# A change to a kernel

A Trainium2 kernel in raw Bass. Each change is traced through the code before it is run; then its result is given, and at the end why.

## The inputs

From the reference program:

~~~python
D_MODEL = 1024
BATCH = 1
SEQ = 512
DEPTH = 1
GRID_W = 64
CTX_LEN = 256
GLA_HEADS = 4
GLA_DK = 64
GLA_DV = 128
GLA_KEY = GLA_HEADS * GLA_DK
GLA_VAL = GLA_HEADS * GLA_DV
GLA_RANK = 16
GLA_CHUNK = 64
GATE_NORMALIZER = 16.0
POOL_WINDOWS = (2, 4, 8, 16)
POOL_GROUPS = 4
POOL_CH = 128
POOL_WIDTH = POOL_GROUPS * POOL_CH
N_BRANCHES = 2
N_EXPERTS = 16
D_EXPERT = 1024
EC_CAPACITY = 2
EPS = 1e-6
CTX_COLS = (GLA_KEY, GLA_VAL, GLA_RANK, GLA_RANK)
N_CTX_COLS = GLA_KEY + GLA_VAL + 2 * GLA_RANK
ALL_COLS = (N_CTX_COLS, GLA_KEY, GLA_VAL, POOL_WIDTH, N_BRANCHES * D_MODEL)
D_IN = N_CTX_COLS + GLA_KEY + GLA_VAL + POOL_WIDTH + N_BRANCHES * D_MODEL
DEPTH_2 = 2
HEAD_DIM = 64
ROPE_THETA = 10000.0
NORM_EPS = 1e-6
QUERY_BLOCK = 128
N_MEM = 256
SWA_HEADS = 8
SWA_KV_HEADS = 2
SWA_WINDOW = 128
NSA_HEADS = 8
NSA_KV_GROUPS = 2
NSA_CMP_BLOCK = 32
NSA_CMP_STRIDE = 16
NSA_SEL_BLOCK = 64
NSA_N_SEL = 16
NSA_WINDOW = 512
NSA_FORCE_BONUS = 1e4
MLA_HEADS = 8
N_BRANCH = 3
def setup_inputs(seed=0):
    out = dict(first_inputs(seed))
    for name, value in second_inputs(seed + 1).items():
        if name != "x":
            out[name + "_2"] = value
    return out
def setup_inputs(seed=0):
    import zlib
    import numpy as np
    out = dict(_drawn_inputs(seed))
    spreads = {}
    factors = {'ctx': 2.72,
     'c_ctx': 3.761,
     'norm1_g': 6.382,
     'norm2_g': 7.023,
     'b_decay': 6.935,
     'gla_norm_g': 8.0,
     'swa_sinks_2': 5.187,
     'nsa_pe_k_2': 8.0,
     'nsa_pe_v_2': 2.712,
     'mla_q_norm_2': 4.65,
     'mla_kv_norm_2': 2.802,
     'norm_xattn_2': 3.425}
    for name, (base, spread) in spreads.items():
        noise = np.random.default_rng([zlib.crc32(name.encode()), seed]).standard_normal(out[name].shape)
        drawn = base * np.exp(spread * noise) if base else spread * noise
        out[name] = jnp.asarray(drawn.astype(out[name].dtype))
    for name, factor in factors.items():
        out[name] = (out[name] * factor).astype(out[name].dtype)
    return out
~~~

## The kernel

This version passes the check below. Parts that the changes do not touch are left out, as marked.

~~~python
from contextlib import ExitStack
import concourse.bass as bass
from concourse import mybir
import numpy as np
F32 = mybir.dt.float32
I32 = mybir.dt.int32
U32 = mybir.dt.uint32
ALU = mybir.AluOpType
ACT = mybir.ActivationFunctionType
AX = mybir.AxisListType
P = 128
T, D, CTX, MEM = 512, 1024, 256, 256
KD, TT = D // P, T // P
# ... lines 14 to 16 left out
E, CAP, FE = 16, 2 * T // 16, 1024
LAYERS = 2
HEADS, HD = 8, 64
# ... lines 20 to 22 left out
NFF = FF // P
# ... lines 24 to 26 left out
SLOT = 8
# ... lines 28 to 35 left out
FF_SLOT = (TILES_LAYER - NFF * 16 - 4 * 48) // SLOT
def slots_of(tiles):
    return -(-tiles // SLOT)
SLOTS_ONE, SLOTS_EXPERT, SLOTS_LAYER = slots_of(TILES_ONE), TILES_EXPERT // SLOT, slots_of(TILES_LAYER)
SLOTS_MEM = TILES_MEM // SLOT
LAYER_AT = [SLOTS_ONE + E * SLOTS_EXPERT, SLOTS_ONE + E * SLOTS_EXPERT + SLOTS_LAYER - SLOTS_MEM]
SLOTS = LAYER_AT[1] + SLOTS_LAYER
MORE = 6
def ring_places():
# ... lines 45 to 48 left out
    place += [order[i % RING] for i in range(SLOTS - LAYER_AT[0])]
    last, before, count, used = {}, [], [], {}
# ... lines 51 to 56 left out
PLACE, BEFORE, LANDINGS = ring_places()
# ... lines 58 to 63 left out
ONE, N_ONE = numbered([
    ("ada", 1), ("adaT", 1), ("pool", 4), ("k", 4), ("r", 2), ("z0", 2), ("q", 2), ("v", 6), ("poolw", 4), ("t0", 2),
    ("z1", 2), ("pm0", 2), ("pm1", 2), ("t1", 2), ("z2", 2), ("pm2", 2), ("pm3", 2), ("t2", 2),
# ... lines 67 to 72 stand in the diff
LATE_AT = [[]] + [LATE[0:4]] + [LATE[4 + 3 * j:7 + 3 * j] for j in range(4)] + [[], []]
LAYS = [numbered([(name, n) for name, n in [
    ("a_fm", 5), ("v", 4),
    ("kcvc", 2), ("b_f0", 2), ("b_f1", 2), ("b_f2", 2),
# ... lines 77 to 80 left out
LAY_SHIFT = [-(LAY_BASE[l] + LAYS[l][0]["b_f2"]) % 3 for l in range(LAYERS)]
# ... lines 82 to 84 left out
LAY_FIXED = {LAYS[0][0]["v"] + 1: 6, LAYS[0][0]["v"] + 2: 7, LAYS[0][0]["v"] + 3: 6, LAYS[0][0]["b_f2"] + 1: 7}
# ... lines 86 to 100 left out
def columns(parts):
    at, n = {}, 0
    for name, width in parts:
        at[name] = (n, width)
        n += width
    return at, n
# ... lines 107 to 128 left out
    add = np.full((TT, P, CB), MASKED / 10, np.float32)
# ... lines 130 to 157 left out
def two_blocks(nc, stream, xT_d, ctxT_d, memT_d, pos_d, cst_d, cs1_d, cse_d, inv_d, pr1_d, pr2_d, out_d):
    ctx = ExitStack()
    with ctx:
# ... lines 161 to 175 left out
        bank = ctx.enter_context(nc.psum_tensor("bank", [P, 8, 512], F32))
# ... lines 177 to 206 left out
        mixT = carve(2048, "p (m t) -> p m t", m=4)
# ... lines 208 to 239 left out
        def slot_tile(p):
            return ring[:, p, :] if p < RING else more[:, p - RING, :]
        where[0] = 0
        cosT, sinT, cosM, sinM = [carve(T) for _ in range(4)]
        pr2 = carve(N_PR2)
        Q = carve(4096, "p (m t) -> p m t", m=8)
# ... lines 246 to 255 left out
        turn1 = carve(T)
        turn2 = carve(T)
        rot = carve(2 * T, "p (b n) -> p b n", b=2)
# ... lines 259 to 298 left out
        hq = h[:, :, :].rearrange("p (u k) (v t) -> p u k v t", u=2, v=2)
# ... lines 300 to 327 left out
        made1, taken1 = sem("made1"), sem("taken1")
        made2, taken2 = sem("made2"), sem("taken2")
# ... lines 330 to 372 left out
        rot_made = sem("rot_made")
# ... lines 374 to 385 left out
        mprod_made, mpart_taken, msnap_made = sem("mprod_made"), sem("mpart_taken"), sem("msnap_made")
        msum_made, mhead_made, mtail_made = sem("msum_made"), sem("mhead_made"), sem("mtail_made")
# ... lines 388 to 390 left out
        class Numbers:
            def __init__(self, first, made_sem, taken_sem, base, shift=0, fixed=None):
                self.first, self.made_sem, self.taken_sem = first, made_sem, taken_sem
                self.base, self.shift, self.fixed = base, shift, fixed or {}
            def no(self, name, t=0):
                return self.first[name] + t
            def bank(self, n):
                return bank[:, self.fixed.get(n, BANK0 + (self.base + n + self.shift) % BANKS), :]
            def wait_made(self, eng, n):
                eng.wait_ge(self.made_sem, self.base + n + 1)
            def wait_taken(self, eng, n):
                eng.wait_ge(self.taken_sem, self.base + n + 1)
# ... lines 403 to 464 left out
        SECTION = [[u for u in UNITS if u["sec"] == s] for s in range(4)]
# ... lines 466 to 468 left out
        def _(sp):
# ... lines 470 to 481 left out
            for s in range(SLOTS):
                if BEFORE[s] is not None:
                    wait_free(BEFORE[s])
                elif s >= RING:
                    sp.wait_ge(made1, ONE["out"] + 1)
                sp.dma_start(slot_tile(PLACE[s]), stream[s]).then_inc(landed[PLACE[s]], 16)
        @block.tensor
        def _(pe):
            class Weights:
# ... lines 491 to 493 left out
                def tile(self, n=1):
                    s = self.pos // SLOT
                    assert (self.pos + n - 1) // SLOT == s
                    if s == self.seen:
                        pe.wait_ge(landed[PLACE[s]], 16 * LANDINGS[s])
                        self.seen += 1
                    a = slot_tile(PLACE[s])[:, (self.pos % SLOT) * P:(self.pos % SLOT + n) * P]
                    self.pos += n
                    return a
                def need(self, s):
                    while self.seen <= s:
                        pe.wait_ge(landed[PLACE[self.seen]], 16 * LANDINGS[self.seen])
                        self.seen += 1
                def done(self):
                    if self.held:
                        return
                    n = self.pos // SLOT - self.back
                    self.back += n
                    self.owed += n
# ... lines 513 to 518 left out
            def mm(out, lhsT, rhs, start, stop, loose=False, free=True):
                ins = pe.matmul(out, lhsT, rhs, start=start, stop=stop, skip_group_check=loose)
                if W.owed and free and not stop:
                    ins.then_inc(slot_read, W.owed)
                    W.owed = 0
                return ins
# ... lines 525 to 528 left out
            def gemm(n, rhs, nk, width=T, m=P, normed=None):
                b = begin(n)
                for k in range(nk):
                    if normed is not None:
                        pe.wait_ge(normed[0], normed[1] + k + 1)
                    ins = mm(b[0:m, 0:width], W.tile(), rhs(k), k == 0, k == nk - 1)
                ins.then_inc(N[0].made_sem, 1)
                W.done()
            def token_part(n, quads, lhs, ks, width):
                for k in ks:
                    ins = mm(N[0].bank(n)[:, 0:width], lhs(k), quads[k][:, 0:width], k == 0, k == len(quads) - 1)
                if ks[-1] == len(quads) - 1:
                    ins.then_inc(N[0].made_sem, 1)
            def gemm_tok(n0, lhs, count, nk, width):
                quads = [W.tile(4) for _ in range(nk)]
                for m in range(count):
                    b = begin(n0 + m)
                    for k in range(nk):
                        ins = mm(b[:, 0:width], lhs(k, m), quads[k][:, 0:width], k == 0, k == nk - 1)
                    ins.then_inc(N[0].made_sem, 1)
                W.done()
            def ms_sum(key, width=T):
# ... lines 551 to 555 left out
                mm(bank[:, MS_BANK, 0:width], c_("ones"), sq[:, 0, 0:width], True, False, free=False)
                pe.wait_ge(squared, sq0 + nk)
                mm(bank[:, MS_BANK, 0:width], c_("ones"), sq[:, 1, 0:width], False, True).then_inc(ms_made, 1)
            def product(b, lhs, rhs, count, first, told, after=None):
                for k in range(count):
                    ins = mm(b[:, 0:H2], lhs(k), rhs(k), first and k == 0, k == count - 1, loose=True)
# ... lines 562 to 567 stand in the diff
                    q = 12 * l + 4 * b + i
                    assert W.pos == s0 * SLOT
                    if l and b == 2 and i == 2:
# ... lines 571 to 573 left out
                    W.need(s0)
                    tiles = lambda f, u: (lambda k: slot_tile(PLACE[s0 + f])[:, P * (4 * u + k):P * (4 * u + k + 1)])
                    otiles = lambda f, u: (lambda k: slot_tile(PLACE[s0 + 2])
# ... lines 577 to 585 stand in the diff
                        pe.wait_ge(mpart_taken, 11 * (q - 1) + 10)
                    product(bank[:, 1, :], sums(1), lambda k: xfold[1][:, k, :], 4, True, mprod_made)
                    product(bank[:, 2, :], sums(0), lambda k: xfold[0][:, k, :], 4, True, mprod_made)
                    if i == 0:
                        pe.wait_ge(o_out, l * 16 + 4 * b + 4)
                    W.need(s0 + 2)
                    product(bank[:, 5, :], otiles(0, 0), lambda k: oq[:, 0, k, 0, :], 2, True, mprod_made)
# ... lines 593 to 595 left out
                    product(bank[:, 3, :], osums(1), lambda k: ofold[:, 1, k, :], 2, True, mprod_made)
                    product(bank[:, 6, :], osums(0), lambda k: ofold[:, 0, k, :], 2, True, mprod_made)
                    pe.wait_ge(msnap_made, 2 * q + 1)
                    product(bank[:, 0, :], tiles(0, 1), lambda k: hq[:, 1, k, 0, :], 4, False, mprod_made)
                    pe.wait_ge(msum_made, 3 * q + 2)
                    pe.wait_ge(mpart_taken, 11 * q + 1)
                    product(bank[:, 1, :], sums(2), lambda k: xfold[2][:, k, :], 4, False, mprod_made)
                    pe.wait_ge(msum_made, 3 * q + 3)
                    W.pos += SLOT
                    W.done()
                    pe.wait_ge(mpart_taken, 11 * q + 2)
                    product(bank[:, 2, :], sums(3), lambda k: hq[:, 1, k, 1, :], 4, False, mprod_made)
                    pe.wait_ge(msnap_made, 2 * q + 2)
                    product(bank[:, 5, :], otiles(0, 1), lambda k: oq[:, 1, k, 0, :], 2, False, mprod_made)
                    pe.wait_ge(mpart_taken, 11 * q + 3)
                    product(bank[:, 3, :], osums(2), lambda k: ofold[:, 2, k, :], 2, False, mprod_made)
                    pe.wait_ge(mpart_taken, 11 * q + 4)
                    product(bank[:, 6, :], osums(3), lambda k: oq[:, 1, k, 1, :], 2, False, mprod_made)
                    pe.wait_ge(mpart_taken, 11 * q + 5)
                    product(bank[:, 1, :], tiles(1, 1), lambda k: xfold[3][:, k, :], 4, False, mprod_made)
                    pe.wait_ge(mpart_taken, 11 * q + 8)
                    product(bank[:, 3, :], otiles(1, 1), lambda k: ofold[:, 3, k, :], 2, False, mprod_made)
                    W.pos += 2 * SLOT
                    W.done()
            def out_round(l, r):
                s0 = LAYER_AT[l] + OUT_SLOT + 4 * r
                q = 2 * l + r
                assert W.pos == s0 * SLOT
                W.need(s0 + 3)
                tiles = lambda f, g, u: (lambda k: slot_tile(PLACE[s0 + 2 * f + g])[:, P * (4 * u + k):P * (4 * u + k + 1)])
# ... lines 626 to 659 left out
            def gate_up_pair(l, p):
                s0 = FF_AT[l] + 4 + 4 * p
# ... lines 662 to 664 left out
                tiles = lambda f, g, u: (lambda k: slot_tile(PLACE[s0 + 2 * f + g])[:, P * (4 * u + k):P * (4 * u + k + 1)])
# ... lines 666 to 694 left out
                for g in range(2):
                    pe.wait_ge(part_taken, 11 * q + 3 + g)
                    product(bank[:, 4 + g, :], sums(3, g), lambda k: hq[:, 1, k, 1, :], 4, False, prod_made)
                for g in range(2):
                    pe.wait_ge(part_taken, 11 * q + 6 + g)
                    product(bank[:, 2 + g, :], tiles(1, g, 1), lambda k: hfold[:, 3, k, :], 4, False, prod_made)
                W.pos += 2 * SLOT
                W.done()
            def down_pair(l, p):
                s0 = FF_AT[l] + 2 * NFF + 6 * p
                q = l * 4 + p
                assert W.pos == s0 * SLOT
                W.need(s0 + 2)
                tiles = lambda half, u: (lambda i: slot_tile(PLACE[s0 + 3 * half + i // 4])
# ... lines 709 to 715 left out
                product(bank[:, 0, :], tiles(0, 0), lambda f: act_q[:, f, 0, 0, :], HF, True, down_made)
# ... lines 717 to 720 left out
                product(bank[:, 1, :], tiles(0, 1), lambda f: act_q[:, f, 1, 0, :], HF, True, down_made)
# ... lines 722 to 724 left out
                W.need(s0 + 5)
                W.pos += 3 * SLOT
                W.done()
                if q:
                    pe.wait_ge(down_taken, 7 * (q - 1) + 7)
                product(bank[:, 2, :], sums(1), fold(1), HF, True, down_made)
                product(bank[:, 3, :], sums(0), fold(0), HF, True, down_made)
                pe.wait_ge(down_taken, 7 * q + 3)
                product(bank[:, 2, :], sums(2), fold(2), HF, False, down_made)
                pe.wait_ge(down_taken, 7 * q + 4)
                product(bank[:, 3, :], sums(3), lambda f: act_q[:, f, 1, 1, :], HF, False, down_made)
                pe.wait_ge(down_taken, 7 * q + 5)
                def read(f):
                    if f % 4 == 3 or f == HF - 1:
# ... lines 739 to 745 stand in the diff
                for j in range(4):
                    ins = mm(b[32 * j:32 * j + 32, :], c2[:, k, :], W.tile(4), k == 0, k == KD - 1, loose=True)
                return ins
            ada_bank = begin(n1("ada"))
            def first_sums(i, width):
                for k in range(KD):
                    pe.wait_ge(x_squared, KD * i + k + 1)
                    mm(bank[:, 3 + i, 0:width], c_("ones"), sq[:, k % 2, 0:width], k == 0, k == KD - 1, free=False
                       ).then_inc(x_summed, 1)
            for k in range(KD):
                ins = ada_step(ada_bank, k)
                if k < KD - 1:
                    W.done()
# ... lines 759 to 761 left out
            ins.then_inc(made1, 1)
            W.done()
# ... lines 764 to 768 left out
            ins.then_inc(made1, 1)
            xh = lambda k: h[:, k, :]
            ch = lambda k: hc[:, k, :]
            for g in range(4):
                gemm(n1("pool", g), xh, KD, normed=(h_made, 0) if g == 0 else None)
            pe.wait_ge(h_made, 2 * KD)
            def gemm2(n):
                ws = [W.tile() for _ in range(KD)]
                for i, (src, w) in enumerate(((xh, T), (ch, CTX))):
                    b = begin(n + i)
                    for k in range(KD):
                        ins = mm(b[:, 0:w], ws[k], src(k), k == 0, k == KD - 1)
                    ins.then_inc(made1, 1)
                W.done()
# ... lines 783 to 786 left out
            def decay_in(d):
                for i, (o, w) in enumerate(((CTX, T), (0, CTX))):
                    b = begin(n1(f"z{d}", i))
                    mm(b[:, 0:w], pr1[:, wuo + P * d:wuo + P * (d + 1)], rbuf[:, o:o + w], True, True
                       ).then_inc(made1, 1)
            def keys_turned(d):
                pe.wait_ge(kd_made, d + 1)
                for i, (a, b_) in enumerate(((0, 4), (4, 6))):
# ... lines 795 to 797 left out
                    ins.then_inc(made1, 1)
            def pool_merge(t):
                gemm(n1(f"pm{t}", 0), xh, KD)
                gemm(n1(f"pm{t}", 1), lambda k: mixT[:, k, :], 4)
            N[0].wait_taken(pe, n1("r", 1))
            decay_in(0)
            gemm(n1("q", 0), xh, KD)
            gemm(n1("q", 1), xh, KD)
            quads = [W.tile(4) for _ in range(KD)]
            for m in range(6):
                b = begin(n1("v", m))
                for k in range(KD):
                    lhs = hc[:, k, P * m:P * m + P] if m < 2 else h[:, k, P * (m - 2):P * (m - 1)]
                    ins = mm(b, lhs, quads[k], k == 0, k == KD - 1)
                ins.then_inc(made1, 1)
            W.done()
            pwo = PR1["poolw"][0]
            for g in range(4):
                b = begin(n1("poolw", g))
                pe.wait_ge(pooled, g + 1)
                mm(b, pr1[:, pwo + P * g:pwo + P * (g + 1)], pT[:, g, :], True, True).then_inc(made1, 1)
            keys_turned(0)
            N[0].wait_taken(pe, n1("poolw", 3))
            for d in range(1, 4):
                decay_in(d)
                pool_merge(2 * d - 2)
# ... lines 824 to 829 stand in the diff
                    c = i if dr == 0 else (3 - i if i < 4 else 15 - i)
                    r = slice(64 * (c % 2), 64 * (c % 2) + 64)
                    for hh in range(4):
                        half = slice(64 * (hh % 2), 64 * (hh % 2) + 64)
                        ins = mm(b[half, P * (hh // 2):P * (hh // 2) + P],
# ... lines 835 to 842 stand in the diff
                hh, m = u // 4, u % 4
                pe.wait_ge(masked, u + 1)
                for dr in range(2):
                    ins = mm(bank[:, hh, P * m:P * (m + 1)], vall[:, 2 + m, P * hh:P * (hh + 1)], pmask[:, u % 2, dr, :],
# ... lines 847 to 849 left out
                for dr in range(2):
                    for c in (2 * m, 2 * m + 1):
                        i = 4 + c if dr == 0 else 11 - c
                        ins = mm(bank[:, hh, CHUNK * c:CHUNK * (c + 1)], SS[r, 2 * dr + hh // 2, i, :],
# ... lines 854 to 857 left out
            def head_sum(hh):
# ... lines 859 to 861 left out
                mm(bank[:, MS_BANK, :], c_("ones"), osq[:, hh, :], True, True).then_inc(o_summed, 1)
            for u in range(17):
                if u < 16:
# ... lines 865 to 867 left out
                    for dr in range(2):
                        d = 2 * dr + hh // 2
                        ins = mm(b[:, P * dr:P * (dr + 1)], km[r, d, P * m:P * (m + 1)], qm[r, d, P * m:P * (m + 1)],
                                 True, True, loose=True)
# ... lines 872 to 878 stand in the diff
            gemm(n1("pm7", 0), xh, KD)
            head_sum(3)
            gemm(n1("pm7", 1), lambda k: mixT[:, k, :], 4)
            for t in range(8):
                for i, k in LATE_AT[t]:
                    ins = ada_step(bank[:, 4 - i, :], k)
                    if k < KD - 1:
                        W.done()
                    else:
                        ins.then_inc(late_made, 1)
                        W.done()
# ... lines 890 to 896 left out
                gemm(n1("merge", 2 * t), xh, KD)
                if t == 0:
                    pe.wait_ge(o_made, 4)
                gemm(n1("merge", 2 * t + 1), lambda k: oT[:, k, :], 4)
            N[0].wait_taken(pe, n1("merge", 15))
            for t in range(8):
                if t == 3:
                    ms_sum(("m", 0), MEM)
                gemm(n1("out", t), lambda k: y[:, k, :], KD)
            ms_sum("rms_2")
            pe.wait_ge(h_made, 3 * KD)
            for j in range(4):
                for k in range(KD):
                    ins = mm(bank[:, j, 0:MEM], W.tile(), mem0[:, k, :], k == 0, k == KD - 1)
                ins.then_inc(kv_made, 1)
                W.done()
            pe.wait_ge(h_made, 4 * KD)
            for m in range(TT):
                for half in range(2):
# ... lines 916 to 918 left out
                    ins.then_inc(made1, 1)
# ... lines 920 to 925 left out
            ins.then_inc(made1, 1)
# ... lines 927 to 930 left out
            ins.then_inc(made1, 1)
# ... lines 932 to 942 left out
            ins.then_inc(made1, 1)
# ... lines 944 to 972 left out
            def square_sum(t):
                pe.wait_ge(both_squared, t + 1)
                mm(bank[:, 0, :], c_("ones"), sq[:, t % 2, :], t == 0, t == KD - 1, free=False).then_inc(both_summed, 1)
            def both(b, lhs, told):
                for k in range(8):
# ... lines 978 to 980 left out
                    ins.then_inc(slot_read if k < 7 else told, 1)
# ... lines 982 to 1017 left out
            for l in range(LAYERS):
                N[0] = Numbers(LAYS[l][0], made2, taken2, LAY_BASE[l], LAY_SHIFT[l], LAY_FIXED)
                no = N[0].no
                ub = l * N_UNITS
                def attend(sec, ready=None, values=None, behind=None):
                    us = SECTION[sec]
                    for s in range(len(us) + 3):
                        if s < len(us):
                            u = us[s]
                            n = ub + u["n"]
                            if ready is not None:
                                ready(s)
                            if n >= 2:
                                pe.wait_ge(exped, n - 1)
                            for side, cols, q, k, start, stop in u["s"]:
                                ins = mm(bank[:, 2 * (n % 2) + side, cols], q, k, start, stop, loose=True)
                            ins.then_inc(scored, 1)
                        if 2 <= s <= len(us) + 1:
                            u = us[s - 2]
                            n = ub + u["n"]
                            pe.wait_ge(scaled, n + 1)
                            if n >= 1:
                                pe.wait_ge(turned_out, n)
                            for side in range(2):
                                for b in range(u["nb"]):
                                    ins = pe.transpose(bank[:, 4 + side, P * b:P * b + P],
                                                       probs[:, n % 3, side, P * b:P * b + P], c_("ident"))
                            ins.then_inc(turned, 1)
                        if s >= 3:
                            u = us[s - 3]
                            n = ub + u["n"]
                            og = l * 16 + u["og"]
                            pe.wait_ge(turned_out, n + 1)
                            if values is not None:
                                values(s - 3)
                            if og >= 2:
                                pe.wait_ge(o_out, og - 1)
                            for part, cols, v, side, block_, start, stop in u["pv"]:
                                ins = mm(bank[part, 6 + og % 2, cols], v, probsT[:, n % 2, side, block_],
                                         start, stop, loose=True)
# ... lines 1058 to 1063 stand in the diff
                    if l and j == 0:
                        ms_sum(("mix", l))
                pe.wait_ge(h_made, hb + KD)
                begin(no("v"))
                v_quads = [W.tile(4) for _ in range(KD)]
                def v_tile(i, ks):
                    m = 3 - i
                    token_part(no("v", i), v_quads, lambda k: h[:, k, P * m:P * m + P], ks, 408)
                def v_behind(s):
# ... lines 1073 to 1079 left out
                    if s == 9:
                        W.done()
# ... lines 1082 to 1086 left out
                attend(0, values=v_values, behind=v_behind)
                merge(l, 0)
                pe.wait_ge(mpart_taken, 11 * (12 * l + 3) + 9)
                gemm(no("kcvc", 0), xh, KD)
                gemm(no("kcvc", 1), xh, KD)
                for j in range(2):
                    gemm(no("b_f0", j), xh, KD)
                b = bank[:, 0, :]
                pe.wait_ge(blocks_made, l + 1)
                for m in range(16):
                    w = W.tile()
                    for i, r in enumerate((slice(0, 64), slice(64, P))):
                        ins = mm(b[r, 0:2 * NCMP], w[:, r], cmpb[i][:, m, :, :], m == 0, m == 15, loose=True)
                ins.then_inc(hid_made, 1)
                W.done()
                for j in range(2):
                    gemm(no("b_f1", j), xh, KD)
                pe.wait_ge(cmp_silu, l + 1)
                for g, r in enumerate((slice(0, 64), slice(64, P))):
                    ins = mm(bank[r, 1, 0:CB], p2("w2k")[0:64, 0:64], cmp_hid[0:64, g, :], True, True, loose=True)
# ... lines 1107 to 1113 left out
                def b_ready(s):
                    if s in (0, 2):
                        N[0].wait_taken(pe, no("b_f1", s // 2))
                    if s == 2:
                        N[0].wait_taken(pe, no("b_f2", 0))
                    if s == 6:
                        N[0].wait_taken(pe, no("b_f2", 1))
# ... lines 1121 to 1181 left out
                if l:
                    pe.wait_ge(h_made, hb + 2 * KD)
                    for j in range(4):
                        gemm(no("xk", j), lambda k: hm[:, k, :], KD, MEM)
# ... lines 1186 to 1188 left out
                for j in range(4):
                    gemm(no("xq", j), lambda k: xg[:, k, :], KD, normed=(xx_made, 8 * l) if j == 0 else None)
# ... lines 1191 to 1195 left out
                attend(3)
                pe.wait_ge(o_out, l * 16 + 16)
                for t in range(8):
                    gemm(no("xo", t), lambda k: OT[:, k, :], 4)
                gemm(no("gu", 0), lambda k: y[:, k, :], KD, normed=(xg_made, l * 16 + KD))
                ms_sum(("f", l))
                gemm(no("gu", 1), lambda k: y[:, k, :], KD)
                gemm(no("gu", 2), xh, KD, normed=(h_made, hb + (1 + l) * KD))
                gemm(no("gu", 3), xh, KD)
# ... lines 1205 to 1208 left out
                W.align(LAYER_AT[1] if l == 0 else SLOTS)
            ms_sum("final")
        @block.scalar
        def _(act):
# ... lines 1213 to 1215 left out
            def norm_squares(key, src, width=T, ready=None, tiles=None):
                i, sq0, add0, nk = NORMS[key]
                for k in range(nk) if tiles is None else tiles:
# ... lines 1219 to 1223 left out
            def norm_root(key, slot_, features, width=T):
                i = NORMS[key][0]
                act.wait_ge(ms_made, i + 1)
                act.activation(rstd[:, slot_, 0:width], bank[:, MS_BANK, 0:width], ACT.Ln, bias=c_("eps"),
                               scale=1.0 / features)
# ... lines 1229 to 1235 stand in the diff
            act.activation(gboth, gboth, ACT.Ln)
            act.drain()
            act.activation(gboth, gboth, ACT.Exp, scale=0.5).then_inc(gain_made, 1)
# ... lines 1239 to 1286 left out
            N.wait_taken(act, n1("pm6", 1))
# ... lines 1288 to 1365 left out
            for l in range(LAYERS):
                N = Numbers(LAYS[l][0], made2, taken2, LAY_BASE[l], LAY_SHIFT[l], LAY_FIXED)
                no = N.no
                ub = l * N_UNITS
                def attend(sec, between=None):
                    us = SECTION[sec]
                    for s in range(len(us) + 3):
                        if s < len(us):
                            u = us[s]
                            n = ub + u["n"]
                            act.wait_ge(biased, n + 1)
                            if u["kind"] == "cmp":
                                p = probs[:, n % 3, :, 0:4 * CB]
                                act.activation(p, p, ACT.Exp).then_inc(exped, 1)
                            else:
                                if n >= 3:
                                    act.wait_ge(turned, n - 2)
                                w = u["nk"] + (u["sink"] is not None)
                                for side in range(2):
                                    ins = act.activation(probs[:, n % 3, side, 0:w], bank[:, 2 * (n % 2) + side, 0:w],
                                                         ACT.Exp, bias=nbias[:, n % 4, side:side + 1],
                                                         accum_out=den[:, n % 4, side:side + 1])
                                ins.then_inc(exped, 1)
                        if 1 <= s <= len(us):
                            u = us[s - 1]
                            n = ub + u["n"]
                            act.wait_ge(turned, n + 1)
                            if n >= 2:
                                act.wait_ge(pv_made, n - 1)
                            act.activation(probsT[:, n % 2, :, 0:P * u["nb"]], bank[:, 4:6, 0:P * u["nb"]], ACT.Copy
                                           ).then_inc(turned_out, 1)
                        if s >= 3 and us[s - 3]["end"]:
                            u = us[s - 3]
                            qt = u["qt"]
                            act.wait_ge(pv_made, ub + u["n"] + 1)
                            act.activation(OT[:, :, P * qt:P * qt + P],
                                           bank[:, 6 + u["og"] % 2, :].rearrange("p (k t) -> p k t", k=4), ACT.Copy
                                           ).then_inc(o_out, 1)
                        if between is not None:
                            between(s)
                if l:
                    act.wait_ge(x_made, l * KD + 1)
# ... lines 1408 to 1414 stand in the diff
                        N.wait_taken(act, no(*ROTATED[at - 2]))
# ... lines 1416 to 1422 stand in the diff
                        for g, made, freed in ((0, 1, 10), (1, 4, 11)):
                            act.wait_ge(mprod_made, 14 * q + made)
                            if q:
                                act.wait_ge(mpart_taken, 11 * (q - 1) + freed)
                            act.activation(first2[:, g, :], bank[:, (0, 5)[g], 0:H2], ACT.Copy).then_inc(msnap_made, 1)
                        act.wait_ge(mprod_made, 14 * q + 7)
                        act.activation(gate4[:, 0:H2], bank[:, 0, 0:H2], ACT.Sigmoid).then_inc(mhead_made, 1)
# ... lines 1430 to 1433 left out
                for j in range(5):
                    rotated("a_fm", j, range(4))
                    if l == 0 and j:
                        norm_squares("rms_f1", lambda k: x[:, k, :], tiles=((0, 1), (2,), (3,), (4, 5, 6, 7))[j - 1])
                attend(0)
# ... lines 1439 to 1447 left out
                for j in range(2):
                    rotated("b_f0", j, range(4))
# ... lines 1450 to 1452 left out
                act.activation(cmp_hid4[64:P, :, :, 0:NCMP], bank[:, 0, :][64:P, 0:2 * NCMP]
                               .rearrange("p (g t c) -> p g t c", g=2, t=1).to_broadcast([64, 2, 4, NCMP]), ACT.Silu)
                act.drain().then_inc(cmp_silu, 1)
# ... lines 1456 to 1462 stand in the diff
                norm_squares(("kv", l), lambda k: lat[:, 3 + k, :], ready=lambda k: N.wait_taken(act, no("lat", 3 + k)))
                norm_root(("kv", l), 1, MLA_C)
                N.wait_taken(act, no("b_f2", 1))
                rotated("kr", 0, (1,))
# ... lines 1467 to 1470 left out
                attend(2)
# ... lines 1472 to 1486 left out
                attend(3)
# ... lines 1488 to 1510 left out
        def _(pool):
# ... lines 1512 to 1515 left out
            for g, w in enumerate(WINDOWS):
                pool.wait_ge(pool_in, g + 1)
                u = pu[g].rearrange("p (r c) -> p r c", r=ROWS)
                src, at, lo = u, 0, 0
                s = 1
                lo, hi = 0, 80
                while s < w:
                    dst = pa[at][:, 0:640].rearrange("p (r c) -> p r c", r=ROWS)
# ... lines 1524 to 1527 left out
                    src, at, s = dst, 1 - at, 2 * s
                base = [pa[i].rearrange("p (r c) -> p r c", c=80)[:, :, 0:64] for i in range(2)]
                if at == 1:
# ... lines 1531 to 1538 left out
                src, at, s, lo, hi = base[0], 1, 1, 0, 24
                while s < w:
                    dst = base[at]
# ... lines 1542 to 1545 left out
                    src, at, s = dst, 1 - at, 2 * s
# ... lines 1547 to 1554 left out
                    if k > 1:
                        pool.wait_ge(added, add0 + k - 1)
                    pool.tensor_tensor(sq[:, 0, 0:width], sq[:, 0, 0:width], sq[:, 1, 0:width], ALU.add
                                       ).then_inc(added, 1)
# ... lines 1559 to 1565 stand in the diff
                dve.tensor_copy(out, N.bank(n)[0:m, 0:width] if src is None else src).then_inc(N.taken_sem, 1)
            def norm(src, dst, gain, slot_, nk, width=T, shift=None, inc=None):
                for k in range(nk):
                    ins = dve.scalar_tensor_tensor(out=dst(k), in0=src(k), scalar=gain(k), in1=rstd[:, slot_, 0:width],
# ... lines 1570 to 1594 left out
            def gain(i, at, c, g):
                dve.scalar_tensor_tensor(out=amp[:, i, :], in0=mods[:, at:at + 8, c], scalar=1.0, in1=p1(g),
# ... lines 1597 to 1599 left out
            modulations(0, N.bank(n1("adaT"))).then_inc(taken1, 1)
# ... lines 1601 to 1615 left out
            for g in range(4):
# ... lines 1617 to 1619 left out
                dve.tensor_copy(pu[g].rearrange("p (r c) -> p r c", r=ROWS)[:, :, 8:72],
                                N.bank(n1("pool", g)).rearrange("p (r c) -> p r c", r=ROWS)).then_inc(taken1, 1)
# ... lines 1622 to 1627 left out
            def chain_a(d):
                if d >= 1:
                    dve.wait_ge(expo_out, d)
                for i, (o, w) in enumerate(((CTX, T), (0, CTX))):
                    n = n1(f"z{d}", i)
                    N.wait_made(dve, n)
                    dve.tensor_scalar(las[:, 0, o:o + w], N.bank(n)[:, 0:w], p1("b_decay", d), None, ALU.add
                                      ).then_inc(taken1, 1)
# ... lines 1636 to 1666 left out
            def take_keys(d):
                for i, (a, b_) in enumerate(((0, 4), (4, 6))):
                    n = n1(f"t{d}", i)
                    N.wait_made(dve, n)
                    dve.tensor_copy(kdT[i][:, 0:b_ - a, d, :],
                                    N.bank(n)[:, 0:P * (b_ - a)].rearrange("p (m c) -> p m c", c=P)
                                    ).then_inc(taken1, 1)
            def pool_merge(t, gate):
                n = n1(f"pm{t}", 1)
                N.wait_made(dve, n)
                dve.wait_ge(gates_made, t + 1)
                dve.tensor_tensor(y[:, t, :], gate, N.bank(n), ALU.mult).then_inc(taken1, 2)
# ... lines 1679 to 1681 left out
            for j in range(2):
                N.wait_made(dve, n1("q", j))
                dve.tensor_scalar(qx[:, j, :], N.bank(n1("q", j)), DKH ** -0.5, None, ALU.mult).then_inc(taken1, 1)
# ... lines 1685 to 1690 left out
            for g in range(4):
                N.wait_made(dve, n1("poolw", g))
                dve.tensor_scalar(mixT[:, g, :], N.bank(n1("poolw", g)), p1("pool_scale", g), None, ALU.mult
                                  ).then_inc(taken1, 1)
# ... lines 1695 to 1705 left out
            for i in range(11):
                for d_ in range(2):
# ... lines 1708 to 1714 left out
                    dr().then_inc(taken1, 1)
# ... lines 1716 to 1725 left out
            for u in range(16):
# ... lines 1727 to 1735 left out
                dr().then_inc(taken1, 1)
# ... lines 1737 to 1767 left out
            for t in range(8):
                n = n1("out", t)
                N.wait_made(dve, n)
                dve.scalar_tensor_tensor(out=x[:, t, :], in0=N.bank(n), scalar=mods[:, 16 + t, 0:1], in1=x[:, t, :],
                                         op0=ALU.mult, op1=ALU.add).then_inc(taken1, 1)
# ... lines 1773 to 1786 left out
            dve.tensor_tensor(aff[:, 0, :, :], lg, stat[:, 0, :].rearrange("p (m o) -> p m o", o=1)
                              .to_broadcast([P, TT, E]), ALU.subtract).then_inc(taken1, 1)
# ... lines 1789 to 1888 left out
            for l in range(LAYERS):
# ... lines 1890 to 1894 left out
                def turned_tile(name, j, out, cos_, sin_, factor=1.0, low=0, raw=None):
                    n = no(name, j)
                    at = ROT[name] + j
                    dve.wait_ge(rot_made, l * N_ROT + at + 1)
# ... lines 1899 to 1905 left out
                    dve.tensor_tensor(out[low:P, :], first[low:P, :], turn2[low:P, :], ALU.add).then_inc(taken2, 1)
                    dr()
                def attend(sec, between=None):
                    us = SECTION[sec]
                    def told(ins):
# ... lines 1911 to 1980 left out
                def slots_landed(s, n):
                    for i in range(s, s + n):
                        dve.wait_ge(landed[PLACE[i]], 16 * LANDINGS[i])
                def fold(out, b11, b12, b21, b22, told):
# ... lines 1985 to 1989 left out
                    dve.tensor_tensor(out(3), b21, out(1), ALU.subtract).then_inc(told, 1)
# ... lines 1991 to 2037 left out
                def merge_pairs(b):
# ... lines 2039 to 2044 left out
                    for i in range(4):
# ... lines 2046 to 2048 left out
                        made = lambda j: dve.wait_ge(mprod_made, 14 * q + j + 1)
# ... lines 2050 to 2077 left out
                        dve.wait_ge(mhead_made, q + 1)
# ... lines 2079 to 2161 left out
                for j in range(5):
                    if j == 1:
                        norm(lambda k: x[:, k, :], lambda k: h[:, k, :], lambda k: mix_gain[:, k:k + 1], 0, KD, inc=h_made)
                    turned_tile("a_fm", j, Q[:, j, :] if j < 4 else K[:, 0, :], cosR, sinR, HD ** -0.5 if j < 4 else 1.0)
# ... lines 2166 to 2171 left out
                attend(0, lambda s: v_taken({1: 1, 5: 2, 10: 3}[s]) if s in (1, 5, 10) else None)
                g0 = l * G_LAYER + 16
# ... lines 2174 to 2180 left out
                dr().then_inc(taken2, 2)
# ... lines 2182 to 2190 left out
                def b_tile(name, j):
                    i = (2 * int(name[-1]) + j + 4) % 6
                    turned_tile(name, j, Q[:, 4 + i, :] if i < 4 else K[:, i - 4, :], cosT, sinT,
                                HD ** -0.5 if i < 4 else 1.0, raw=Q[:, i, :] if i < 4 else None)
                for j in range(2):
                    b_tile("b_f0", j)
                for j in range(2):
                    b_tile("b_f1", j)
                dve.wait_ge(cmp_made, 2 * l + 1)
                dve.tensor_copy(kcmp, bank[:, 1, 0:CB])
                dve.wait_ge(cmp_made, 2 * l + 2)
                for t in range(4):
                    r = slice(CB * t, CB * t + CB)
# ... lines 2204 to 2210 stand in the diff
                wait_root("q")
                norm(lambda k: lat[:, k, :], lambda k: lat[:, k, :], lambda k: p2("qn", k), 0, 3)
                dr().then_inc(lat_normed, 1)
                take(N, no("lat", 4), lat[:, 4, :])
                n = no("kr", 0)
                dve.wait_ge(rot_made, l * N_ROT + ROT["kr"] + 1)
                dve.tensor_tensor(K[0:32, 4, :], N.bank(n)[0:32, :], cosM[0:32, :], ALU.mult)
                dve.tensor_tensor(turn2[0:32, :], rot[0:32, ROT["kr"] % 2, :], sinM[0:32, :], ALU.mult).then_inc(taken2, 1)
                dr()
                dve.tensor_tensor(K[0:32, 4, :], K[0:32, 4, :], turn2[0:32, :], ALU.add)
# ... lines 2221 to 2224 left out
                def mla_take(kind, i):
# ... lines 2226 to 2233 left out
                    if kind == "nope":
                        dve.tensor_scalar(Q[:, i, :], N.bank(n), MLA_D ** -0.5, None, ALU.mult).then_inc(taken2, 1)
                    elif kind == "rope":
                        dve.scalar_tensor_tensor(out=Q[:, 4 + i, :], in0=N.bank(n), scalar=MLA_D ** -0.5, in1=cosM,
                                                 op0=ALU.mult, op1=ALU.mult).then_inc(taken2, 1)
                    else:
                        dve.scalar_tensor_tensor(out=turn2, in0=N.bank(n), scalar=MLA_D ** -0.5, in1=sinM,
                                                 op0=ALU.mult, op1=ALU.mult)
                        dr()
                        dve.tensor_tensor(Q[:, 4 + i, :], Q[:, 4 + i, :], turn2, ALU.add).then_inc(taken2, 1)
# ... lines 2244 to 2252 left out
                attend(2, mla_between)
# ... lines 2254 to 2259 left out
                def residual(name, tell=False, gain_=None):
                    for t in range(8):
                        n = no(name, t)
                        N.wait_made(dve, n)
                        dve.tensor_tensor(x[:, t, :], N.bank(n), x[:, t, :], ALU.add).then_inc(taken2, 1)
# ... lines 2265 to 2274 left out
                for j in range(4):
                    N.wait_made(dve, no("xq", j))
                    dve.scalar_tensor_tensor(out=Q[:, j, :], in0=N.bank(no("xq", j)), scalar=P ** -0.5, in1=rstd[:, 0, :],
                                             op0=ALU.mult, op1=ALU.mult).then_inc(taken2, 1)
# ... lines 2279 to 2287 left out
                dve.wait_ge(gates_made, g0 + 1)
                dve.tensor_tensor(act_ff[:, 0, :], sig[:, 0, :], tmp[:, :], ALU.mult).then_inc(taken2, 2)
# ... lines 2290 to 2308 left out
                def down_sum(p, chunks):
                    s0 = FF_AT[l] + 2 * NFF + 6 * p
# ... lines 2311 to 2335 left out
                dve.wait_ge(gates_made, g0 + 2)
                dve.tensor_tensor(act_ff[:, 1, :], sig[:, 1, :], N.bank(no("gu", 3)), ALU.mult).then_inc(taken2, 2)
# ... lines 2338 to 2384 left out
                for p in range(4):
                    q = 4 * l + p
                    xq = xflat[:, 2 * T * p:2 * T * p + 2 * T].rearrange("p (i t) -> p i t", i=4)
                    def add_product(i, b, part):
                        dr()
                        dve.wait_ge(down_made, 7 * q + i + 1)
                        dve.tensor_tensor(xq[:, part, :], xq[:, part, :], bank[:, b, 0:H2], ALU.add).then_inc(down_taken, 1)
# ... lines 2392 to 2409 left out
ROTATIONS = [("a_fm", 5), ("b_f0", 2), ("b_f1", 2), ("b_f2", 2), ("kr", 1)]
ROT, N_ROT = numbered(ROTATIONS)
ROTATED = [(name, j) for name, n in ROTATIONS for j in range(n)]
G_LAYER = 2
MERGE_SLOT, OUT_SLOT = (9, 31, 54), 66
FF_AT = [LAYER_AT[0] + FF_SLOT - SLOTS_MEM, LAYER_AT[1] + FF_SLOT]
def weight_stream(w):
    stream = np.zeros((SLOTS, P, SLOT * P), np.float32)
    at = [0]
    def put(block, tiles=1):
# ... lines 2420 to 2431 left out
        at[0] = slots * SLOT
# ... lines 2433 to 2448 left out
    def pool_merge(t):
        fm(win, 3104 + P * t)
        fm(w["w_pool_proj"][0], P * t, 4)
# ... lines 2452 to 2600 left out
~~~

## The check

Each version is built for the chip and then run in the instruction-level simulator with its race detector on. The run must end, and the outputs must be finite and agree with the reference within bounds. A version can fail by a data race, a semaphore race, a deadlock, NaN or inf, wrong values, a read of memory that it has not written, or a refusal by the build. The simulator fills memory that was never written with NaN and refuses most reads of bytes that still belong to an earlier tile.

## Change 1, to the kernel above

~~~diff
--- before.py
+++ after.py
@@ -67,6 +67,7 @@
     ("z3", 2), ("pm4", 2), ("pm5", 2), ("t3", 2), ("kv", 12), ("pm6", 2), ("kv_", 10),
     ("s0", 4), ("g0", 1), ("s1", 4), ("g1", 1), ("s2", 4), ("g2", 1), ("s3", 4), ("g3", 1), ("pm7", 2),
     ("merge", 16), ("out", 8), ("h2k", 8), ("logits", 1), ("affT", 1), ("slotT", 1)])
+ONE_FIXED = {ONE["pm6"]: 3, ONE["g0"]: 2}
 def kv_no(i, dr):
     return ONE["kv"] + 2 * i + dr if i < 6 else ONE["kv_"] + 2 * (i - 6) + dr
 LATE = [(i, k) for i in range(2) for k in range(KD)]
@@ -562,6 +563,14 @@
                     if after is not None:
                         after(k)
                 ins.then_inc(told, 1)
+            def merge_head(l, b):
+                s0, q = LAYER_AT[l] + MERGE_SLOT[b], 12 * l + 4 * b
+                assert W.pos == s0 * SLOT
+                W.need(s0)
+                if q:
+                    pe.wait_ge(mhead_made, q)
+                product(bank[:, 0, :], lambda k: slot_tile(PLACE[s0])[:, P * k:P * (k + 1)], lambda k: hq[:, 0, k, 0, :], 4,
+                        True, mprod_made)
             def merge(l, b):
                 for i in range(4):
                     s0 = LAYER_AT[l] + MERGE_SLOT[b] + 3 * i
@@ -577,9 +586,9 @@
                                            [:, P * (4 * f + 2 * u + k):P * (4 * f + 2 * u + k + 1)])
                     sums = lambda j: (lambda k: gate_sums[j][:, P * k:P * k + P])
                     osums = lambda j: (lambda k: branch_sums[j][:, P * k:P * k + P])
-                    if q:
+                    if i:
                         pe.wait_ge(mhead_made, q)
-                    product(bank[:, 0, :], tiles(0, 0), lambda k: hq[:, 0, k, 0, :], 4, True, mprod_made)
+                        product(bank[:, 0, :], tiles(0, 0), lambda k: hq[:, 0, k, 0, :], 4, True, mprod_made)
                     pe.wait_ge(xfold_made, 2 * l + 1 + (b == 2))
                     pe.wait_ge(msum_made, 3 * q + 1)
                     if q:
@@ -739,7 +748,7 @@
                         W.pos += SLOT
                         W.done()
                 product(bank[:, 2, :], tiles(1, 1), fold(3), HF, False, down_made, after=read)
-            N[0] = Numbers(ONE, made1, taken1, 0)
+            N[0] = Numbers(ONE, made1, taken1, 0, 0, ONE_FIXED)
             n1 = N[0].no
             pe.wait_ge(c2_ready, 1)
             def ada_step(b, k):
@@ -824,6 +833,12 @@
                 pool_merge(2 * d - 1)
                 keys_turned(d)
             N[0].wait_taken(pe, n1("t3", 1))
+            def part(n, ks):
+                for k in ks:
+                    ins = mm(N[0].bank(n), W.tile(), xh(k), k == 0, k == KD - 1)
+                if ks[-1] == KD - 1:
+                    ins.then_inc(made1, 1)
+                    W.done()
             for i in range(11):
                 for dr in range(2):
                     b = begin(kv_no(i, dr))
@@ -835,8 +850,9 @@
                                  kdT[c // 8][r, c // 2 % 4, 2 * dr + hh // 2, half],
                                  vall[r, c // 2, P * hh:P * hh + P], True, True, loose=True)
                     ins.then_inc(made1, 1)
+                part(n1("pm6" if i < 6 else "g0", 0), ((0, 1), (2, 3), (4,), (5,), (6,), (7,), (0,), (1,), (2,), (3,), (4,))[i])
                 if i == 5:
-                    pool_merge(6)
+                    gemm(n1("pm6", 1), lambda k: mixT[:, k, :], 4)
             pe.wait_ge(gla_ops, 4)
             pe.wait_ge(state_made, 11)
             def intra(u):
@@ -872,7 +888,9 @@
                     ins.then_inc(made1, 1)
                 if u >= 1:
                     intra(u - 1)
-                if u % 4 == 3:
+                if u in (1, 2, 3):
+                    part(n1("g0"), (4 + u,))
+                elif u % 4 == 3:
                     gemm(n1(f"g{u // 4}"), xh, KD)
                 if u % 4 == 2 and u > 4:
                     head_sum(u // 4 - 1)
@@ -1058,6 +1076,8 @@
                             ins.then_inc(pv_made, 1)
                         if behind is not None:
                             behind(s)
+                        if sec < 3 and s == len(us):
+                            merge_head(l, sec)
                 hb = H_AT[l]
                 for j in range(5):
                     gemm(no("a_fm", j), lambda k: y[:, k, :], KD, normed=(xg_made, l * 16) if j == 0 else None)
@@ -1229,7 +1249,7 @@
                 act.drain()
                 act.activation(rstd[:, slot_, 0:width], rstd[:, slot_, 0:width], ACT.Exp, scale=-0.5
                                ).then_inc(rstd_made, 1)
-            N = Numbers(ONE, made1, taken1, 0)
+            N = Numbers(ONE, made1, taken1, 0, 0, ONE_FIXED)
             n1 = N.no
             act.wait_ge(loaded_pr1, 16)
             act.wait_ge(gain_squared, 1)
@@ -1408,7 +1428,7 @@
                     act.dma_start(pr2, pr2_d[l]).then_inc(loaded_pr2, 16)
                     norm_squares(("mix", l), lambda k: x[:, k, :], ready=lambda k: act.wait_ge(x_made, l * KD + k + 1))
                     norm_root(("mix", l), 0, D)
-                def rotated(name, j, quarters):
+                def rotated(name, j, quarters, told=True):
                     n, at = no(name, j), ROT[name] + j
                     N.wait_made(act, n)
                     if at >= 2:
@@ -1416,7 +1436,8 @@
                     for q in quarters:
                         ins = act.activation(rot[32 * (q ^ 1):32 * (q ^ 1) + 32, at % 2, :],
                                              N.bank(n)[32 * q:32 * q + 32, :], ACT.Copy)
-                    ins.then_inc(rot_made, 1)
+                    if told:
+                        ins.then_inc(rot_made, 1)
                 def merge_gates(b, between=None):
                     for i in range(4):
                         q = 12 * l + 4 * b + i
@@ -1456,7 +1477,7 @@
                 for j in range(2):
                     rotated("b_f1", j, range(4))
                 rotated("b_f2", 0, range(4))
-                attend(1, lambda s: rotated("b_f2", 1, range(4)) if s == 2 else None)
+                attend(1, lambda s: rotated("b_f2", 1, range(2 * s - 4, 2 * s - 2), s == 3) if s in (2, 3) else None)
                 merge_gates(1)
                 norm_squares(("q", l), lambda k: lat[:, k, :], ready=lambda k: N.wait_taken(act, no("lat", k)))
                 norm_root(("q", l), 0, MLA_R)
@@ -1559,7 +1580,7 @@
         @block.vector
         def _(dve):
             dr = dve.drain
-            N = Numbers(ONE, made1, taken1, 0)
+            N = Numbers(ONE, made1, taken1, 0, 0, ONE_FIXED)
             n1 = N.no
             def take(N, n, out, src=None, m=P, width=512):
                 N.wait_made(dve, n)
@@ -2204,7 +2225,23 @@
                     ins = dve.tensor_copy(vcmp[r, t, :], bank[r, 2, 0:P])
                 ins.then_inc(cmp_taken, 1)
                 dve.wait_ge(sgate_made, l + 1)
-                attend(1, lambda s: b_tile("b_f2", s // 3) if s in (0, 3) else None)
+                def b_between(s):
+                    n, i, at = no("b_f2", 1), 3, ROT["b_f2"] + 1
+                    if s == 0:
+                        b_tile("b_f2", 0)
+                    if s == 2:
+                        N.wait_made(dve, n)
+                        dve.tensor_scalar(Q[:, i, :], N.bank(n), HD ** -0.5, None, ALU.mult)
+                    if s == 3:
+                        dve.scalar_tensor_tensor(out=turn1, in0=N.bank(n), scalar=HD ** -0.5, in1=cosT,
+                                                 op0=ALU.mult, op1=ALU.mult)
+                    if s == 4:
+                        dve.wait_ge(rot_made, l * N_ROT + at + 1)
+                        dve.scalar_tensor_tensor(out=turn2, in0=rot[:, at % 2, :], scalar=HD ** -0.5, in1=sinT,
+                                                 op0=ALU.mult, op1=ALU.mult)
+                        dr()
+                        dve.tensor_tensor(Q[:, 4 + i, :], turn1, turn2, ALU.add).then_inc(taken2, 1)
+                attend(1, b_between)
                 merge_pairs(1)
                 for j in range(4):
                     take(N, no("lat", j), lat[:, j, :])
~~~

### Trace

1. The diff, hunk by hunk.
   - `ONE_FIXED`: `pm6` tile 0 goes to bank 3, `g0` to bank 2.
   - `merge_head(l, b)`: the first product of a merge into bank 0, incrementing `mprod_made`. `merge` skips that product when `i` is 0.
   - PE, ACT and DVE `Numbers(ONE, ...)` all receive the fixed map.
   - `part(n, ks)`: pieces of the `pm6` and `g0` gemms run inside the 11-trip state loop and at `u` = 1, 2, 3.
   - PE `attend` calls `merge_head` at `s == len(us)` for sections 0 to 2.
   - ACT `rotated` gains `told`; `b_f2` tile 1 is split over s = 2 and s = 3.
   - DVE `b_between`: `b_f2` tile 1 is split over s = 2, 3, 4, touching `Q[:, 3]`, `turn1`, `turn2`, `Q[:, 7]`, `rot`, `taken2`.

2. Do the parts cover each k once, in numbering order? Trips i = 0..5 give `(0,1) (2,3) (4) (5) (6) (7)`, so `pm6` tile 0 stops at i = 5, after the twelfth `kv` increment of `made1`. That matches the order `("kv", 12), ("pm6", 2)`. Trips 6..10 give k = 0..4 for `g0`, then u = 1, 2, 3 give 5, 6, 7. The `g0` increment at u = 3 follows `s0`'s fourth. The weight tiles are still consumed as pm6 (8), pm6 tile 1 (4), g0 (8). Counts hold.

3. Are banks 3 and 2 free? `part` has no `begin`. Bank 3's earlier user is `first_sums`, whose result must have been normalised before h existed. `intra(u)` uses bank `hh = u // 4`, so bank 2 is first written by `intra(8)` at u = 9 and bank 3 by `intra(12)` at u = 13. The in-order `made1`/`taken1` numbering puts the take of `g0` before the takes of s1 and g1. The lines of `begin` are left out, but with three rotating banks a tile must follow the take of the tile three before it, so tiles after `g0 + 3` (u = 6) imply that `g0` was taken. All three PSUM users of these numbers receive the map. The partial sums are safe too: the Trainium skill's PSUM page says a first matmul clears bits only within its own bank, and no other group is opened in bank 3 or bank 2 meanwhile.

4. Does `merge_head` overwrite live scores in bank 0? Scores use `2 * (n % 2) + side`, so bank 0 belongs to even units. At s = len the PE has already executed `pe.wait_ge(scaled, n + 1)` for unit len-2, which follows its exponent. Unit len-1 lies in banks 2 and 3 if each section has an even count. The unit table is left out; 16 units fit eight heads on two sides over four query tiles, and the `b_ready` waits at 0, 2 and 6 fit two units per head pair, which leaves an even count in section 1, with its `cmp` units, only likely. Transposes and values that follow use banks 4 to 7. This closes as far as the printed lines go.

5. Do the merge counts survive? For i = 0 the product comes earlier but is still the first `mprod_made` increment of that q. `if q` became `if i`; the dropped i = 0 wait is `if q: pe.wait_ge(mhead_made, q)` inside `merge_head`. Its operand `hq` views `h`, waited on by `pe.wait_ge(h_made, hb + KD)` before section 0. `W.pos` at that point depends on interleaved gemms whose lines are partly left out; section 0 ends its v tiles by s = 9.

6. Can the split rotation deadlock? Here at = 5 + 2 + 2 + 1 = 10, so `rot[:, 0, :]` is used. DVE at s = 4 waits for `rot_made`, which ACT gives at its s = 3. That requires ACT's wait for the turn of unit 2, which the PE issues at its s = 4 after unit 2 is scaled. Formerly DVE at s = 3 waited on ACT at s = 2, needing unit 1. The whole chain moves one step, and PE needs the tile only at s = 6. No cycle appears.

7. Is the data flow in `b_between` whole? For j = 1, i = (4 + 1 + 4) % 6 = 3, so raw goes to `Q[:, 3]` and turned to `Q[:, 7]`, as `b_tile` did. `turn1` is written at s = 3 and read at s = 4 after `dr()`. `taken2` rises once, on the final add, after the drain. The PE wait at s = 6 therefore covers both Q rows. Whether the left-out DVE attend uses `turn1` cannot be seen.

8. Who reads the tile's bank, and when? Tile `b_f2` 1 has fixed bank 7 in the map (`LAYS[0][0]["b_f2"] + 1: 7`). ACT reads it with `N.bank(n)[32 * q:32 * q + 32, :]`, quarters 0 and 1 at s = 2, quarters 2 and 3 at s = 3. The earlier `turned_tile` began with `dve.wait_ge(rot_made, l * N_ROT + at + 1)` before its tile arithmetic, and the `kr` code likewise waits before reading its bank, so ACT had finished first. The new code reads the bank at s = 2 after only `N.wait_made(dve, n)`, and again at s = 3 with no wait of its own. Its `rot_made` wait stands at s = 4.

9. Does anything else order those reads? Both engines wait for the same `made2` count, which orders them against the PE only. ACT's s = 2 copies come after its wait for unit 1's turn, which can imply earlier DVE scaling, but not the `tensor_scalar` that DVE issues after its s = 2 work. No increment follows that `tensor_scalar` directly. In the other direction, ACT's quarters 0 and 1 carry no increment, since `told` is false at s = 2. ACT quarters 2 and 3 and the DVE product at s = 3 are equally without a direct link. The left-out DVE attend waits concern scores and might order some pairs, yet a wait on an exponent of ACT's s = 2 precedes the copies there.

10. Are two reads a fault? The Trainium skill's PSUM page states that ScalarE and VectorE reading the same bank and the same 32-partition quadrant at once is a collision, read against read included. The DVE reads span all 128 partitions, so each ACT quarter overlaps. It is a PSUM bank conflict that the removed early `rot_made` wait had excluded.

11. Weighing: the bank 2 and 3 moves, the part counts and `merge_head` close on printed waits or plausible parity. The unordered ACT and DVE reads of bank 7 remain and recur in both layers. The likely failure is a bank conflict. The doubt is whether the left-out attend waits order the pairs.

Verdict before the run: it fails with a data race (chance of passing: 36 in 100).

### Result

The version failed with a data race.

~~~text
PsumBankConflict: PSUM bank conflict (core 0): Activation READ(bank) and the earlier DVE READ(bank) both use PSUM bank 7, partitions 0-31, and nothing orders them: the earlier instruction is DVE instruction #716 and engine Activation is only synchronized with DVE instructions through #715.
Prior Instruction I-16302 : DVE TensorScalarPtr wait:S[made2]>=17 out=[dt.float32@arena_set+3917:[[28112, 128], [1, 512]]] in=[dt.float32@bank_set+3584:[[4096, 128], [1, 512]], 0.125] op0=AluOpType.mult reverse0=False op1=AluOpType.bypass reverse1=False apply_transpose=False is_tensor_scalar_addr=False is_scalar_tensor_tensor=False is_tensor_tensor_scan=False negate_second_output=False 
Current Instruction I-12906 : ACT Activation wait:S[taken2]>=15 out=[dt.float32@arena_set+923469:[[28112, 32], [1, 512]]] in=[dt.float32@bank_set+3584:[[4096, 32], [1, 512]], 0, 1, 0] func=ActivationFunctionType.Copy 
~~~

## Trying a fix

Steps 8 to 10 found it. DVE #716, waiting for `made2` 17 and scaling by 0.125, is the `tensor_scalar` at s = 2; the Activation, waiting for `taken2` 15, is `rotated` on partitions 0-31 of bank 7. The repair must put both early DVE reads behind `rot_made`, which keeps the split of the copies.

~~~diff
--- before.py
+++ after.py
@@ -2230,16 +2230,14 @@
                     if s == 0:
                         b_tile("b_f2", 0)
-                    if s == 2:
-                        N.wait_made(dve, n)
+                    if s == 4:
+                        dve.wait_ge(rot_made, l * N_ROT + at + 1)
                         dve.tensor_scalar(Q[:, i, :], N.bank(n), HD ** -0.5, None, ALU.mult)
-                    if s == 3:
                         dve.scalar_tensor_tensor(out=turn1, in0=N.bank(n), scalar=HD ** -0.5, in1=cosT,
                                                  op0=ALU.mult, op1=ALU.mult)
-                    if s == 4:
-                        dve.wait_ge(rot_made, l * N_ROT + at + 1)
                         dve.scalar_tensor_tensor(out=turn2, in0=rot[:, at % 2, :], scalar=HD ** -0.5, in1=sinT,
                                                  op0=ALU.mult, op1=ALU.mult)
                         dr()
                         dve.tensor_tensor(Q[:, 4 + i, :], turn1, turn2, ALU.add).then_inc(taken2, 1)
+                        dr()
                 attend(1, b_between)
                 merge_pairs(1)
~~~

`rot_made` rises on ACT's last copy at s = 3, after all four quarters in ACT's order, so both DVE reads of bank 7 now follow them in each layer. The wait and the single `taken2` increment stay at s = 4, before the PE's need at s = 6, so no count moves and no new cycle arises. The main risk is a second fault behind this one, most likely where `merge_head` enters bank 0 in sections 1 and 2, whose unit table is left out. Chance of passing: 77 in 100.

The patched version passed the check.

The run confirms that the build and the simulator's checks accept the patched version, which was not run on a chip. The patch cures the fault: both DVE reads of bank 7 follow ACT's last copy. It gives up the spread of DVE's work on `b_f2` tile 1 over s = 2, 3 and 4, and with it the overlap with ACT's copies, but keeps ACT's split. No run tested the added `dr()` alone, so its need is not proven.

## Why change 1 failed

The rule comes from the message and the Trainium skill's PSUM page: ScalarE and VectorE on one bank and 32-partition quadrant at once collide, reads included, and raise `PSUM_COLLISION`; colliding reads mostly return wrong data. A run on a chip would be harmed whenever the two reads overlap in time (not run). Before the change, `turned_tile` put its `rot_made` wait ahead of the tile's printed arithmetic; its later lines are partly left out.

The trace in hindsight. The forecast was right. Steps 8 to 10 decided it. The message settles step 9's doubt for the reported pair: no left-out attend wait orders that DVE read before the ACT copy. The s = 3 pair that step 9 also suspects is not named by the message; the patched version moves that read behind the wait as well. Steps 3, 4 and 5 leaned on left-out lines (`begin`, the unit table, the position of `W`); the patched version keeps `merge_head`, the `part` calls and the bank 2 and 3 moves, so those doubts close for the simulator only. On step 7's doubt about `turn1`: the patched version writes and reads it within s = 4.

To carry over. When a change splits a two-engine handover of a PSUM tile, check that every two accesses of one bank and 32-partition quadrant by different engines, reads included, are still ordered one way or the other by a completion count. Here ScalarE's count `rot_made` does it. A shared wait on the matmul orders neither reader against the other.
